# A change to a kernel

A Trainium2 kernel in raw Bass. Each change is traced through the code before it is run; then its result is given, and at the end why.

## The inputs

From the reference program:

~~~python
D_MODEL = 1024
BATCH = 1
SEQ = 512
DEPTH = 2
N_BRANCHES = 4
BRANCH_WIDTH = 256
HEAD_DIM = 64
N_HEADS = BRANCH_WIDTH // HEAD_DIM
N_IDX_HEADS = 4
IDX_DIM = 32
TOPK_MAX = 256
CONV_WIDTH = 3
CHUNK = 128
N_GROUPS = 4
GROUP_DIM = BRANCH_WIDTH // N_GROUPS
Q_BLOCK = 128
PLE_DIM = 256
ROPE_THETA = 10000.0
EPS = 1e-6
IDX_W_SCALE = (N_IDX_HEADS * IDX_DIM) ** -0.5
IN_SPLITS = (
    BRANCH_WIDTH, BRANCH_WIDTH, BRANCH_WIDTH,
    N_IDX_HEADS * IDX_DIM, IDX_DIM, N_IDX_HEADS,
    BRANCH_WIDTH, BRANCH_WIDTH, BRANCH_WIDTH,
    BRANCH_WIDTH, BRANCH_WIDTH, BRANCH_WIDTH,
    BRANCH_WIDTH, BRANCH_WIDTH,
    N_BRANCHES * BRANCH_WIDTH,
    N_BRANCHES * D_MODEL,
)
IN_COLS = sum(IN_SPLITS)
_first_inputs = first_inputs
_narrow_inputs = first_inputs
DEPTH_2 = 1
A_HEADS = 16
A_HEAD_DIM = 64
A_WIDTH = A_HEADS * A_HEAD_DIM
DILATED_PATTERNS = ((128, 1), (512, 4), (2048, 16))
N_BUCKETS = 32
MAX_EXACT = N_BUCKETS // 2
MAX_DISTANCE = 2048
M_HEADS = 4
def setup_inputs(seed=0):
    out = dict(first_inputs(seed))
    for name, value in second_inputs(seed + 1).items():
        if name != "x":
            out[name + "_2"] = value
    return out
def setup_inputs(seed=0):
    import zlib
    import numpy as np
    out = dict(_drawn_inputs(seed))
    spreads = {}
    factors = {}
    for name, (base, spread) in spreads.items():
        noise = np.random.default_rng([zlib.crc32(name.encode()), seed]).standard_normal(out[name].shape)
        drawn = base * np.exp(spread * noise) if base else spread * noise
        out[name] = jnp.asarray(drawn.astype(out[name].dtype))
    for name, factor in factors.items():
        out[name] = (out[name] * factor).astype(out[name].dtype)
    return out
~~~

## The kernel

This version passes the check below. Parts that the changes do not touch are left out, as marked.

~~~python
P = 128
WIDTH = 256
CHUNK = 8 * 260
PROJECTIONS = ["aq", "ak", "idx", "av", "cq", "ck", "cv", "dv", "du", "bc", "bx", "bb", "g1", "g3", "g2", "g0"]
def layer_chunks():
    ch = [("proj", n) for n in PROJECTIONS]
    for d in range(8):
        ch += [("logits", (d, 0)), ("logits", (d, 1)), ("branch", d)]
    ch += [("out", e) for e in range(4)]
    ch += [("ple", 0), ("ple", 1)]
    return ch + [("pgate", e) for e in range(4)]
def attention_chunks():
# ... lines 13 to 24 left out
def build_program(nc, a):
# ... lines 26 to 37 left out
    KT = D // P
    TT = S // P
    W = 256
# ... lines 41 to 47 left out
    CH_B, CH_C, CH_D, CH_E = attention_chunks(), [("xm", 0), ("xm", 1)], head_chunks(0), tail_chunks()
# ... lines 49 to 52 left out
    order = [("ssx", 4), ("rsx", 5)]
    order += [("rotq0", 4), ("rotq1", 5), ("rotk0", 6), ("rotk1", 7), ("roti0", 4), ("roti1", 5)]
# ... lines 55 to 64 stand in the diff
                  (("AO", tt), 7)]
    order += [("ssy", 6), ("rsy", 7)]
# ... lines 67 to 80 left out
        before = None
        def __init__(self, chunks, side, rounds=1):
# ... lines 83 to 103 left out
    MPROJ = Phase(CH_C, order_c, 4)
    MGATE = Phase([], order_g)
    MHEAD = Phase(CH_D, order_d, 4)
    TAIL = Phase(CH_E, order_e)
    now = [LAYERS]
    GROUPS, NCH = LAYERS.groups, LAYERS.n
    ctx = ExitStack()
    with ctx:
# ... lines 112 to 145 left out
        U = place("U", [P, KT, S])
# ... lines 147 to 166 left out
        dvt = place("dvt", [P, TT, W], at=eb + 28672)
        az = place("az", [P, 10 * P], at=eb)
        ws = place("ws", [P, 4, P], at=eb + 8192)
# ... lines 170 to 187 left out
        KB = 1024
# ... lines 189 to 211 left out
        yacc = place("yacc", [P, KT, S], at=R2)
# ... lines 213 to 215 left out
        xch = place("xch", [P, 4, S], at=R2 + 40 * KB)
        pm = place("pm", [P, 10 * P], at=R2 + 48 * KB)
        yh_hi = place("yh_hi", [P, 4, S], F32R, at=R2 + 56 * KB)
# ... lines 219 to 248 left out
        banks = [ctx.enter_context(nc.psum_tensor(f"bank{b}", [P, 512], F32)) for b in range(8)]
        def sem(name):
            return ctx.enter_context(nc.semaphore(name))
# ... lines 252 to 254 left out
        full = [sem(f"full{b}") for b in range(8)]
        emptied = [sem(f"emptied{b}") for b in range(8)]
# ... lines 257 to 265 left out
        conv_ready, conv_tanh, xc_ready = sem("conv_ready"), sem("conv_tanh"), sem("xc_ready")
        stored = [sem("stored0"), sem("stored1")]
        zero_ready = sem("zero_ready")
        g_rows, g_abs, g_ln, g_neg, g_cols, g_em = (sem(n) for n in ("g_rows", "g_abs", "g_ln", "g_neg", "g_cols", "g_em"))
        mh_ready = sem("mh_ready")
        head_in = sem("head_in")
        e_ready, e_exp = sem("e_ready"), sem("e_exp")
        skipped = sem("skipped")
        hn_var, hn_rstd, hn_ready = sem("hn_var"), sem("hn_rstd"), sem("hn_ready")
        zm_tanh = sem("zm_tanh")
        yh_ready, yh_rounded, yh_split = sem("yh_ready"), sem("yh_rounded"), sem("yh_split")
# ... lines 277 to 302 left out
        cw_exp = sem("cw_exp")
# ... lines 304 to 313 left out
        dve_step = sem("dve_step")
# ... lines 315 to 320 stand in the diff
        def wait_full(eng, l, key, back=0):
            b, n = now[0].side[key]
            eng.wait_ge(full[b], l * now[0].nb[b] + (now[0].b0[b] + n + 1 - back * now[0].nb[b]))
            return banks[b]
        def wait_empty(eng, l, key):
            b, n = now[0].side[key]
            eng.wait_ge(emptied[b], l * now[0].nb[b] + (now[0].b0[b] + n))
            return banks[b]
# ... lines 329 to 333 left out
        def acc_full(eng, l, g):
            eng.wait_ge(full[g % 4], acc_count(l, g, 1))
# ... lines 336 to 378 left out
        def second_products(pe, product, weights, act, part, column_sums, spread):
# ... lines 380 to 382 left out
            def logits(i, m, tt):
                out = wait_empty(pe, 0, ("L", m, tt, i))
                rows = slice(64 * (m % 2), 64 * (m % 2) + 64)
# ... lines 386 to 394 left out
            def values(i, m, tt):
# ... lines 396 to 398 left out
                rows = slice(64 * (m % 2), 64 * (m % 2) + 64)
# ... lines 400 to 433 left out
            def tile_step(r, t, step):
# ... lines 435 to 443 left out
                if step == 1:
                    pe.wait_ge(xc_ready, r * 4 + (t + 1))
                    for m, key in ((0, "qm"), (1, "km")):
                        out = wait_empty(pe, r, (key, t))
                        pe.matmul(out[:, :], bd[:, t, m, :], xc[:, u, b, :], start=True, stop=True).then_inc(full[4 + m], 1)
# ... lines 449 to 453 left out
                if step == 3:
# ... lines 455 to 458 left out
                    last.then_inc(full[6], 1)
            now[0] = MGATE
            wait_empty(pe, 0, "gates")
# ... lines 462 to 473 left out
            r = MPROJ.rounds - 1
            for s in range(8):
                part(r, 1, s)
                tile_step(r, s // 4, s % 4)
            for s in range(8):
                tile_step(r, 2 + s // 4, s % 4)
            now[0] = MGATE
            pe.matmul(banks[7][0:8, :], small2[:, 32:40], xT[:, 0, :], start=False, stop=True,
                      skip_group_check=True).then_inc(full[7], 1)
            wait_emptied(pe, 0, "gates")
            out = wait_empty(pe, 0, "f")
            pe.matmul(out[0:4, :], ident[0:8, 4:8], gt[0:8, 0, :], start=True, stop=True).then_inc(full[4], 1)
            out = wait_empty(pe, 0, "cols")
            pe.wait_ge(g_neg, 1)
            for n, t in ((0, 1), (16, 3)):
                for tt in range(TT):
                    last = pe.transpose(out[:, n + 4 * tt:n + 4 * tt + 4], gt[0:4, t, tt * P:(tt + 1) * P], ident[0:4, 0:4])
            last.then_inc(full[5], 1)
            now[0] = MHEAD
            def scores(h, bank):
                out = wait_empty(pe, h, ("sc", bank))
                js = (2, 3) if bank == 2 else (bank,)
                for j in js:
                    o = out[:, WOFF[j] - WOFF[js[0]]:WOFF[j] - WOFF[js[0]] + S - j * P]
                    for e in range(4):
                        last = pe.matmul(o, kh[:, e, j * P:(j + 1) * P], qh[:, e, j * P:S], start=e == 0, stop=e == 3)
                last.then_inc(full[4 + bank], 1)
            def weight_of(j, tt):
                return pm[:, WOFF[j] + (tt - j) * P:WOFF[j] + (tt - j + 1) * P]
            def denominators(h):
# ... lines 504 to 509 left out
                last.then_inc(full[7], 1)
            def numerators(h, tt):
# ... lines 512 to 514 left out
                last.then_inc(full[4 + tt % 2], 1)
            def turn_h(h, tt):
                out = wait_empty(pe, h, ("hT", tt))
                pe.wait_ge(hn_ready, h * 4 + (tt + 1))
                for e in range(4):
                    last = pe.transpose(out[:, e * P:(e + 1) * P], qh[:, tt, e * P:(e + 1) * P], ident)
                last.then_inc(full[6 + tt % 2], 1)
            def head(h):
                for c in range(4):
                    for s in range(8):
                        part(h, c, s)
                        if c == 0 and s == 0:
                            out = wait_empty(pe, h, "M")
                            pe.wait_ge(mh_ready, h + 1)
                            pe.matmul(out[:, :], ones[0:4, :], negM_h[:, :],
                                      start=True, stop=True).then_inc(full[7], 1)
                        if c == 0 and 1 <= s <= 3:
                            if s == 1:
                                pe.wait_ge(head_in, h * 64 + 64)
                            scores(h, s - 1)
                        if c == 1 and s == 6:
                            denominators(h)
                        if c == 2 and s in (0, 1, 3, 4):
                            numerators(h, {0: 0, 1: 1, 3: 2, 4: 3}[s])
                        if c == 3 and 2 <= s <= 5:
                            turn_h(h, s - 2)
                for c in (4, 5):
                    for k in range(4):
# ... lines 543 to 546 left out
                        for n, g in enumerate(MHEAD.groups[c]):
                            if k == 0:
                                acc_empty(pe, h, g)
                            last = product(banks[g % 4][:, :], [(weights(c, k * S + n * P, P), (yh_hi[:, k, :], yh_lo[:, k, :]))],
                                           k == 0, k == 3)
                            if k == 3:
                                last.then_inc(full[g % 4], 1)
            with pe.Fori(0, MHEAD.rounds - 1) as h:
                head(h)
            head(MHEAD.rounds - 1)
            now[0] = TAIL
            for c in range(TAIL.n):
                for s in range(8):
                    part(0, c, s)
# ... lines 561 to 563 left out
        def second_scalar(act, round_weights):
            def evacuate(l, g, dst, func=ACT.Copy, scale=1.0, bias=0.0):
                src = acc_full(act, l, g)
                act.activation(dst, src[:, 0:S], func, scale=scale, bias=bias).then_inc(emptied[g % 4], 1)
            def move(l, key, dst, src, scale=1.0):
                wait_full(act, l, key)
                act.activation(dst, src, ACT.Copy, scale=scale).then_inc(emptied[now[0].side[key][0]], 1)
# ... lines 571 to 574 left out
            for k in range(KT):
                act.wait_ge(h_ready, DEPTH * 16 + k + 1)
                act.activation(h_hi[:, k, :], h2[:, k, :], ACT.Copy).then_inc(h_rounded, 1)
            def exps(i, m, tt):
                wait_emptied(act, 0, ("L", m, tt, i))
                n = (tt + 1) * P
                act.activation(probs2[:, tt % 2, 0:n], probs2[:, tt % 2, 0:n], ACT.Exp, scale=-1.0,
                               bias=small2[:, tt:tt + 1], accum_out=small2[:, 4 + tt:5 + tt]).then_inc(pexp2, 1)
# ... lines 583 to 597 left out
            for c in range(ATTN.n):
                if 3 <= c < 19:
# ... lines 600 to 609 left out
                    rows = slice(64 * (m % 2), 64 * (m % 2) + 64)
# ... lines 611 to 689 left out
            r = MPROJ.rounds - 1
            chunk_moves(r, 0, r, 1)
            chunk_moves(r, 2, None, None)
            def load_head(h):
# ... lines 694 to 702 stand in the diff
            act.wait_ge(g_abs, 1)
# ... lines 704 to 709 stand in the diff
            def head(h, last=False):
                act.wait_ge(head_in, h * 64 + 64)
                for e in range(4):
                    act.activation(xch[:, e, :], xch[:, e, :], ACT.Copy,
# ... lines 714 to 717 left out
                for c in range(2):
                    for b in range(2):
                        g = MHEAD.groups[c][b]
                        src = acc_full(act, h, g)
                        act.activation(qh[:, 2 * b:2 * b + 2, c * W:(c + 1) * W], src[:, :].rearrange("p (t n) -> p t n", t=2),
                                       ACT.Tanh, scale=0.5).then_inc(emptied[g % 4], 1)
                    round_weights(h, c + 2)
                for c in (2, 3):
                    for b in range(2):
                        g = MHEAD.groups[c][b]
                        src = acc_full(act, h, g)
                        act.activation(kh[:, 2 * (c - 2) + b, :], src[:, :], ACT.Tanh, scale=0.5).then_inc(zm_tanh, 1)
                        if c == 2 and b == 1:
                            act.wait_ge(hn_var, h + 1)
                            act.activation(small2[:, 48:52], small2[:, 48:52], ACT.Sqrt).then_inc(hn_rstd, 1)
                    if c == 2:
                        round_weights(h, 4)
                for e in range(4):
                    act.wait_ge(yh_ready, h * 4 + (e + 1))
                    act.activation(yh_hi[:, e, :], xch[:, e, :], ACT.Copy).then_inc(yh_rounded, 1)
                round_weights(h, 5)
                if not last:
                    act.wait_ge(yh_split, h * 4 + 4)
                    load_head(h + 1)
# ... lines 742 to 752 left out
            def round_merged(k):
                act.wait_ge(fm_ready, k + 1)
                act.activation(m_hi[:, k, :], yacc[:, k, :], ACT.Copy).then_inc(h_rounded, 1)
# ... lines 756 to 779 left out
        def second_vector(dve, rstd_of, add_square):
# ... lines 781 to 784 left out
            def link(ins):
                step[0] += 1
                ins.then_inc(dve_step, 1)
                dve.wait_ge(dve_step, step[0])
# ... lines 789 to 887 left out
            wait_full(dve, 0, "gates")
            dve.tensor_scalar(gt[0:8, 0, :], banks[7][0:8, :], bif[:, 0:1], None, ALU.add).then_inc(emptied[7], 1)
            wait_emptied(dve, 0, "gates")
# ... lines 891 to 898 left out
            link(dve.tensor_scalar(negM[:, :], gt[0:4, 2, :], -1.0, None, ALU.mult))
            wait_full(dve, 0, "cols")
            dve.tensor_copy(small2[:, 0:32], banks[5][:, 0:32]).then_inc(emptied[5], 1)
            wait_emptied(dve, 0, "cols")
            for u in range(2):
                dve.wait_ge(stored[u], MPROJ.rounds * 64 + 64)
            link(dve.memset(yacc[:, :, :], 0.0))
            dve.wait_ge(g_em, 1)
            now[0] = MHEAD
            def head(h):
                begin()
                dve.tensor_scalar(negM_h[:, :], negM[:, :], ident[0:4, ds(h, 1)], None, ALU.mult).then_inc(mh_ready, 1)
                src = wait_full(dve, h, "M")
                for j in range(TT):
# ... lines 913 to 929 left out
                dve.tensor_copy(d, banks[7][:, 0:4]).then_inc(emptied[7], 1)
# ... lines 931 to 962 left out
                for tt in range(TT):
                    src = wait_full(dve, h, ("hT", tt))
                    for e in range(4):
                        o = xch[:, e, tt * P:(tt + 1) * P]
                        ins = dve.scalar_tensor_tensor(o, src[:, e * P:(e + 1) * P], par2[:, ds(4 * h + (HEAD_G + e), 1)], o,
                                                       ALU.mult, ALU.add)
                        if e == 3:
                            ins.then_inc(emptied[6 + tt % 2], 1)
                    wait_emptied(dve, h, ("hT", tt))
                silu_z(h, 3, 1)
                for e in range(4):
                    dve.scalar_tensor_tensor(xch[:, e, :], xch[:, e, :], 0.5, kh[:, e, :], ALU.mult, ALU.mult).then_inc(yh_ready, 1)
                for c in (4, 5):
                    for n, g in enumerate(MHEAD.groups[c]):
                        d = 4 * (c - 4) + n
                        src = acc_full(dve, h, g)
                        dve.tensor_tensor(yacc[:, d, :], src[:, :], yacc[:, d, :], ALU.add).then_inc(emptied[g % 4], 1)
                        acc_emptied(dve, h, g)
            def silu_z(h, c, b):
                g = MHEAD.groups[c][b]
                e = 2 * (c - 2) + b
                dve.wait_ge(zm_tanh, h * 4 + (e + 1))
                dve.scalar_tensor_tensor(kh[:, e, :], kh[:, e, :], 1.0, banks[g % 4][:, :], ALU.add, ALU.mult)\
                   .then_inc(emptied[g % 4], 1)
                acc_emptied(dve, h, g)
# ... lines 988 to 993 left out
            for k in range(KT):
                acc_emptied(dve, 0, TAIL.groups[k // 2][k % 2])
                link(dve.scalar_tensor_tensor(yacc[:, k, :], th2[:, k % 4, :], 1.0, yacc[:, k, :], ALU.add, ALU.mult))
                dve.tensor_tensor(yacc[:, k, :], yacc[:, k, :], mrg[:, k, :], ALU.add).then_inc(fm_ready, 1)
# ... lines 998 to 1008 left out
        def second_pool(pool, split_weights):
# ... lines 1010 to 1022 left out
            now[0] = MPROJ
            with pool.Fori(0, MPROJ.rounds) as r:
                split_weights(r, 0)
                split_weights(r, 1)
            now[0] = MHEAD
            def head(h, last=False):
                for c in range(2, 5):
                    split_weights(h, c)
                for e in range(4):
                    split(yh_lo[:, e, :], xch[:, e, :], yh_hi[:, e, :], yh_rounded, h * 4 + (e + 1), yh_split)
# ... lines 1033 to 1076 left out
        def _(pe):
# ... lines 1078 to 1089 left out
            def part(l, c, s):
                kind, i = now[0].chunks[c]
                token_major = i in TOKEN_MAJOR or kind in ("v", "om")
                if s == 0:
                    pe.wait_ge(w_split, split_count(l, c, 0))
                if s == (1 if token_major else 2):
                    pe.wait_ge(w_split, split_count(l, c, 1))
                b = s // 4
                g = now[0].groups[c][b]
                if s % 4 == 0:
                    acc_empty(pe, l, g)
                acc = banks[g % 4]
                if token_major:
                    tt, half = 2 * b + s % 4 // 2, s % 2
                    last = product(acc[:, (tt % 2) * W:(tt % 2 + 1) * W],
                                   [(act(k, slice(tt * P, (tt + 1) * P)), weights(c, k * W, W))
                                    for k in range(4 * half, 4 * half + 4)], half == 0, half == 1)
                else:
                    stride = 260 if i == "idx" else W
                    for k in (2 * (s % 4), 2 * (s % 4) + 1):
                        first = {("proj", "aq"): 0, ("out", 0): 8, ("pgate", 0): 16, ("q", 0): DEPTH * 24,
                                 ("fo", 0): DEPTH * 24 + 8}.get((kind, i))
                        if s < 4 and first is not None:
                            pe.wait_ge(h_split, l * 24 + (first + k + 1))
                        x = {"pa": (y_hi[:, k, :], y_lo[:, k, :]), "fo": (m_hi[:, k, :], m_lo[:, k, :])}.get(kind) or act(k)
                        last = product(acc[:, :], [(weights(c, k * stride + b * P, P), x)], k == 0, k == KT - 1)
                if s % 4 == 3:
                    last.then_inc(full[g % 4], 1)
            def rotate(l, key, mat, src):
                out = wait_empty(pe, l, key)
                pe.matmul(out[:, :], mat, src, start=True, stop=True).then_inc(full[now[0].side[key][0]], 1)
            def index_logits(l, tt):
                n = (tt + 1) * P
                for h in range(4):
                    out = wait_empty(pe, l, ("idx", tt, h))
                    rows = slice(32 * h, 32 * h + 32)
                    pe.matmul(out[:, 0:n], iqk[rows, 0, tt * P:(tt + 1) * P], iqk[rows, 1, 0:n],
                              start=True, stop=True).then_inc(full[4 + h], 1)
            def c_scores(l, h, what):
                rows = slice(64 * (h % 2), 64 * (h % 2) + 64)
                i = h // 2
                for bank in range(3):
                    out = wait_empty(pe, l, (what, h, bank))
                    js = (2, 3) if bank == 2 else (bank,)
                    for j in js:
# ... lines 1135 to 1137 left out
                        if what == "Sx":
                            for jj in range(j, TT):
                                last = pe.matmul(o[:, (jj - j) * P:], upinc_neg if jj == j else ones_neg,
                                                 sp[:, WOFF[jj]:WOFF[jj] + S - jj * P], start=False, stop=jj == TT - 1)
                    last.then_inc(full[4 + bank], 1)
            def c_values(l, h):
                out = wait_empty(pe, l, ("CO", h))
                rows = slice(64 * (h % 2), 64 * (h % 2) + 64)
                for j in range(TT):
# ... lines 1147 to 1163 stand in the diff
                pe.matmul(out[:, 0:(tt + 1) * P], aq[rows, h // 2, tt * P:(tt + 1) * P],
                          ak[rows, h // 2, 0:(tt + 1) * P], start=True, stop=True).then_inc(full[4 + h % 2], 1)
            def a_transpose(l, tt, h):
# ... lines 1167 to 1170 left out
                last.then_inc(full[6], 1)
            def a_values(l, tt, h):
                if h == 0:
                    wait_empty(pe, l, ("AO", tt))
                wait_emptied(pe, l, ("T", tt, h))
                rows = slice(64 * (h % 2), 64 * (h % 2) + 64)
# ... lines 1177 to 1179 left out
                if h == 3:
                    last.then_inc(full[7], 1)
            def side(l, c, s):
# ... lines 1183 to 1190 left out
                if c == 2 and s == 7:
# ... lines 1192 to 1196 left out
                    last.then_inc(full[6], 1)
# ... lines 1198 to 1204 left out
                    index_logits(l, 3 - s // 3)
# ... lines 1206 to 1223 stand in the diff
                        a_logits(l, tt, 0)
# ... lines 1225 to 1240 left out
            def column_sums(l, key, total, count):
# ... lines 1242 to 1245 left out
                last.then_inc(full[now[0].side[key][0]], 1)
            def spread(l, key, diagonal, count):
                out = wait_empty(pe, l, key)
                pe.wait_ge(diag_ready, count)
                pe.matmul(out[:, :], ones, diagonal[:, :], start=True, stop=True).then_inc(full[now[0].side[key][0]], 1)
# ... lines 1251 to 1294 left out
        def _(act):
# ... lines 1296 to 1300 left out
            def round_weights(l, c):
# ... lines 1302 to 1308 left out
                for cols in (slice(0, n // 2), slice(n // 2, n)):
                    act.activation(w_hi[:, slot, cols], w_raw[:, slot, cols], ACT.Copy).then_inc(w_rounded, 1)
# ... lines 1311 to 1315 left out
            def evacuate(l, g, dst, scale=1.0):
                src = acc_full(act, l, g)
                act.activation(dst, src[:, :], ACT.Copy, scale=scale).then_inc(emptied[g % 4], 1)
            def move_side(l, key, dst, src, func=ACT.Copy, scale=1.0):
                wait_full(act, l, key)
                act.activation(dst, src, func, scale=scale).then_inc(emptied[now[0].side[key][0]], 1)
# ... lines 1322 to 1324 left out
            def round_tile(l, k, first, src):
                act.activation(h_hi[:, k, :], src, ACT.Copy).then_inc(h_rounded, 1)
            def a_exp(l, tt, h):
                wait_emptied(act, l, ("L", tt, h))
                n = (tt + 1) * P
                act.activation(probs[:, h % 2, 0:n], probs[:, h % 2, 0:n], ACT.Exp, scale=-1.0,
                               bias=small[:, 24 + h:25 + h], accum_out=small[:, 28 + h:29 + h]).then_inc(pexp, 1)
            def a_move(l, tt, h):
                move_side(l, ("T", tt, h), probT[:, h % 2, 0:(tt + 1) * P], banks[6][:, 0:(tt + 1) * P])
            def index_relu(l, tt):
                for h in range(4):
# ... lines 1336 to 1338 left out
                    move_side(l, ("idx", tt, h), relu[:, h, 0:n], banks[4 + h][:, 0:n], ACT.Relu)
# ... lines 1340 to 1345 stand in the diff
                if c > 12:
                    act.wait_ge(o_f32, l * 8 + 2 * (c - 12))
                act.activation(cvt[:, b, :], src[:, :], ACT.Tanh, scale=0.5).then_inc(th_ready, 1)
            def round_branch(l, c):
                n = int(CH[c][1][1])
                for b in range(2):
                    act.wait_ge(o_f32, l * 8 + (2 * (c - 12) + b + 1))
                    act.activation(o_hi[:, 2 * n + b, :], U[:, 2 * n + b, :], ACT.Copy).then_inc(o_rounded, 1)
# ... lines 1354 to 1359 left out
            with act.Fori(0, DEPTH) as l:
                square_root(l, 1, small[:, 44:48])
                for k in range(KT):
                    act.wait_ge(h_ready, l * 16 + (k + 1))
                    round_tile(l, k, 0, U[:, k, :])
# ... lines 1365 to 1371 stand in the diff
                        for bank in range(3):
# ... lines 1373 to 1379 left out
                        act.activation(az[:, :], az[:, :], ACT.Ln, bias=1.0).then_inc(z_ln, 1)
                    if 12 <= c:
                        tt = c - 12
                        a_exp(l, tt, 0)
                        a_exp(l, tt, 1)
                        a_move(l, tt, 0)
                        a_exp(l, tt, 2)
                        a_move(l, tt, 1)
                    dst = {"aq": raw[:, 0:2, :], "ak": raw[:, 2:4, :], "idx": raw[:, 4:6, :], "cq": cq, "ck": ck,
                           "du": U[:, 6:8, :], "bc": U[:, 2:4, :]}.get(name)
                    if name in TOKEN_MAJOR:
# ... lines 1391 to 1403 stand in the diff
                                acc_emptied(act, l, g)
                        gate_tanh(l, c, 0)
                        a_exp(l, tt, 3)
                        a_move(l, tt, 2)
                        a_move(l, tt, 3)
# ... lines 1409 to 1424 stand in the diff
                round_branch(l, 15)
                for d in range(KT):
                    c = 16 + 3 * d
                    for n in range(4):
# ... lines 1429 to 1432 left out
                        act.activation(th[:, n, :], src[:, :], ACT.Tanh, scale=0.5,
                                       bias=pcur[:, BM + 8 * n + d:BM + 8 * n + d + 1]).then_inc(emptied[g % 4], 1)
                        if n % 2:
                            round_weights(l, c + n // 2 + 2)
                    if d == 2:
                        act.wait_ge(p_in, l * 16 + 16)
                        for i in range(2):
                            act.activation(pT_hi[:, i, :], ptok[:, i, :], ACT.Copy).then_inc(pt_rounded, 1)
# ... lines 1441 to 1446 left out
                for c in range(40, 44):
                    for b, g in enumerate(GROUPS[c]):
                        e = 2 * (c - 40) + b
                        src = acc_full(act, l, g)
                        act.activation(U[:, e, :], src[:, :], ACT.Copy).then_inc(emptied[g % 4], 1)
# ... lines 1452 to 1473 left out
        def _(dve):
# ... lines 1475 to 1524 left out
            def link(ins):
                steps[0] += 1
                ins.then_inc(dve_step, 1)
                dve.wait_ge(dve_step, steps[0])
# ... lines 1529 to 1559 left out
            def top_keys(tt, rounds=range(P // 8)):
                n = (tt + 1) * P
                kp = keep[:, KOFF[tt]:KOFF[tt] + n]
                top8 = small[:, 36:44]
                for r in rounds:
                    link(dve.max(top8, kp))
                    link(dve.match_replace(kp, top8, kp, MARK))
                if rounds[-1] == P // 8 - 1:
                    link(dve.tensor_scalar(kp, kp, -3.1e38, NEG, ALU.is_gt, ALU.mult))
# ... lines 1569 to 1587 left out
            def d_weights(l):
                dve.wait_ge(ws_in, l * 16 + 16)
                dve.tensor_tensor(ws[:, :, :], ws[:, :, :], trilT.unsqueeze(1).broadcast_to((P, 4, P)),
                                  ALU.mult).then_inc(ws_ready, 1)
            def d_output(l):
                for g in GROUPS[8]:
                    acc_emptied(dve, l, g)
                for i in range(2):
# ... lines 1596 to 1602 stand in the diff
                return [(WOFF[j], WOFF[j] - WOFF[js[0]], S - j * P) for j in js]
            def c_softplus(l, h):
                dve.wait_ge(z_ln, l * 4 + (h + 1))
                for bank in range(3):
                    n = (512, 384, 384)[bank]
                    o = WOFF[bank]
                    dve.scalar_tensor_tensor(sp[:, o:o + n], banks[4 + bank][:, 0:n], 0.0, az[:, o:o + n],
                                             ALU.max, ALU.add).then_inc(emptied[4 + bank], 1)
                for bank in range(3):
                    wait_emptied(dve, l, ("Z", h, bank))
                for j in range(TT):
                    ins = dve.tensor_tensor(sp[:, WOFF[j]:WOFF[j] + P], sp[:, WOFF[j]:WOFF[j] + P], trisT, ALU.mult)
                    if j == 3:
                        ins.then_inc(sp_ready, 1)
            def c_weights(l, h):
                for bank in range(3):
                    src = wait_full(dve, l, ("Sx", h, bank))
                    n = (512, 384, 384)[bank]
                    o = WOFF[bank]
                    dve.tensor_scalar(wt[:, o:o + n], src[:, 0:n], 0.0, None, ALU.min).then_inc(emptied[4 + bank], 1)
                for bank in range(3):
                    wait_emptied(dve, l, ("Sx", h, bank))
                for j in range(TT):
                    ins = dve.tensor_tensor(wt[:, WOFF[j]:WOFF[j] + P], wt[:, WOFF[j]:WOFF[j] + P], trisT_add, ALU.add)
                    if j == 3:
                        ins.then_inc(cw_ready, 1)
            def b_gate_x(l):
                for g in GROUPS[9]:
                    acc_emptied(dve, l, g)
                for b, g in enumerate(GROUPS[10]):
                    src = acc_full(dve, l, g)
                    dve.tensor_tensor(U[:, 2 + b, :], U[:, 2 + b, :], src[:, :], ALU.mult).then_inc(emptied[g % 4], 1)
                    acc_emptied(dve, l, g)
            def b_conv(l):
                for b in range(2):
                    y, o = U[:, 2 + b, :], cvt[:, b, :]
                    w = [pcur[:, CW + 2 * k + b:CW + 2 * k + b + 1] for k in range(3)]
                    link(dve.tensor_scalar(o, y, w[2], pcur[:, CB + b:CB + b + 1], ALU.mult, ALU.add))
                    link(dve.scalar_tensor_tensor(o[:, 1:S], y[:, 0:S - 1], w[1], o[:, 1:S], ALU.mult, ALU.add))
                    link(dve.scalar_tensor_tensor(o[:, 2:S], y[:, 0:S - 2], w[0], o[:, 2:S], ALU.mult, ALU.add))
                for b, g in enumerate(GROUPS[11]):
                    src = acc_full(dve, l, g)
                    dve.tensor_tensor(U[:, 2 + b, :], cvt[:, b, :], src[:, :], ALU.mult).then_inc(emptied[g % 4], 1)
                    acc_emptied(dve, l, g)
# ... lines 1647 to 1657 left out
            def a_norm(l, tt, h):
                n = (tt + 1) * P
                dve.wait_ge(pexp, l * 16 + (4 * tt + h + 1))
                link(dve.reciprocal(small[:, 32 + h:33 + h], small[:, 28 + h:29 + h]))
                dve.tensor_scalar(probs[:, h % 2, 0:n], probs[:, h % 2, 0:n], small[:, 32 + h:33 + h], None,
                                  ALU.mult).then_inc(pn_ready, 1)
            def gate(l, c, b):
                n, g = int(CH[c][1][1]), GROUPS[c][b]
                dve.wait_ge(th_ready, l * 8 + (2 * (c - 12) + b + 1))
                dve.scalar_tensor_tensor(cvt[:, b, :], cvt[:, b, :], 1.0, banks[g % 4][:, :], ALU.add, ALU.mult)\
                   .then_inc(emptied[g % 4], 1)
                acc_emptied(dve, l, g)
                o = U[:, 2 * n + b, :]
                dve.scalar_tensor_tensor(o, o, 0.5, cvt[:, b, :], ALU.mult, ALU.mult).then_inc(o_f32, 1)
            with dve.Fori(0, DEPTH) as l:
# ... lines 1673 to 1692 left out
                top_keys(3)
                top_keys(2, range(0, 5))
                c_softplus(l, 0)
# ... lines 1696 to 1717 stand in the diff
                    a_max(l, tt, 1)
                    a_norm(l, tt, 0)
                    a_max(l, tt, 2)
                    a_norm(l, tt, 1)
# ... lines 1722 to 1733 stand in the diff
                    elif c == 14:
                        gate(l, c, 0)
                        a_norm(l, tt, 3)
                    else:
                        gate(l, c, 0)
# ... lines 1739 to 1887 left out
def host_constants():
# ... lines 1889 to 1900 left out
    part, col = i[:, None], i[None, :]
# ... lines 1902 to 1932 left out
~~~

## The check

Each version is built for the chip and then run in the instruction-level simulator with its race detector on. The run must end, and the outputs must be finite and agree with the reference within bounds. A version can fail by a data race, a semaphore race, a deadlock, NaN or inf, wrong values, a read of memory that it has not written, or a refusal by the build. The simulator fills memory that was never written with NaN and refuses most reads of bytes that still belong to an earlier tile.

## Change 1, to the kernel above

~~~diff
--- before.py
+++ after.py
@@ -55,10 +55,11 @@
     order += [("iw", 6)]
     order += [(("idx", tt, h), 4 + h) for tt in (3, 2, 1) for h in range(4)]
     for h in range(4):
-        if h == 2:
-            order += [(("dmix", 0), 4), (("dmix", 1), 5)]
         order += [(("Z", h, j), 4 + j) for j in range(3)]
-        order += [(("Sx", h, j), 4 + j) for j in range(3)] + [(("CO", h), 7)]
+        order += [(("CO", h - 1), 7)] if h else []
+        order += [(("dmix", 0), 7), (("dmix", 1), 7)] if h == 3 else []
+        order += [(("Sx", h, j), 4 + j) for j in range(3)]
+    order += [(("CO", 3), 7)]
     for tt in range(4):
         order += [(("L", tt, 0), 4), (("L", tt, 1), 5), (("T", tt, 0), 6), (("L", tt, 2), 4),
                   (("T", tt, 1), 6), (("L", tt, 3), 5), (("T", tt, 2), 6), (("T", tt, 3), 6),
@@ -315,6 +316,7 @@
         act_step = sem("act_step")
         y_out = sem("y_out")
         block = ctx.enter_context(nc.Block())
+        SUM_AT = 6
         WOFF = [0, 4 * P, 7 * P, 9 * P]
         KOFF = {3: 0, 2: 4 * P, 1: 7 * P}
         G_PRE, G_POST, BM, CW, CB = 0, 8, 16, 48, 54
@@ -694,9 +696,6 @@
                 for dst, src in ((qh, q_s), (kh, k_s), (xch, xc_s)):
                     act.dma_start(dst[:, :, :], src[:, ds(4 * h, 4), :]).then_inc(head_in, 16)
                 act.dma_start(vh[:, :, :], v_s[:, :, ds(h * S, S)]).then_inc(head_in, 16)
-            for u in range(2):
-                act.wait_ge(stored[u], MPROJ.rounds * 64 + 64)
-            load_head(0)
             now[0] = MGATE
             wait_full(act, 0, "f")
             act.activation(gt[0:4, 1, :], banks[4][0:4, :], ACT.Abs).then_inc(g_abs, 1)
@@ -704,6 +703,9 @@
             act.activation(gt[0:4, 1, :], gt[0:4, 1, :], ACT.Exp, scale=-1.0).then_inc(g_abs, 1)
             act.wait_ge(g_abs, 2)
             act.activation(gt[0:4, 1, :], gt[0:4, 1, :], ACT.Ln, bias=1.0).then_inc(g_ln, 1)
+            for u in range(2):
+                act.wait_ge(stored[u], MPROJ.rounds * 64 + 64)
+            load_head(0)
             wait_emptied(act, 0, "cols")
             act.activation(small2[:, 16:32], small2[:, 16:32], ACT.Exp).then_inc(g_em, 1)
             now[0] = MHEAD
@@ -1147,17 +1149,16 @@
                     last = pe.matmul(out[rows, j * P:S], cv[:, j, 64 * h:64 * h + 64],
                                      wt[:, WOFF[j]:WOFF[j] + S - j * P], start=j == 0, stop=j == TT - 1)
                 last.then_inc(full[7], 1)
-            def d_mix(l):
+            def d_mix(l, i):
                 pe.wait_ge(ws_ready, l + 1)
                 pe.wait_ge(vn_ready, l + 1)
-                for i in range(2):
-                    out = wait_empty(pe, l, ("dmix", i))
-                    for g in (2 * i, 2 * i + 1):
-                        rows = slice(64 * (g % 2), 64 * (g % 2) + 64)
-                        for tt in range(TT):
-                            last = pe.matmul(out[rows, tt * P:(tt + 1) * P], dvt[:, tt, 64 * g:64 * g + 64],
-                                             ws[:, g, :], start=True, stop=True)
-                    last.then_inc(full[4 + i], 1)
+                out = wait_empty(pe, l, ("dmix", i))
+                for g in (2 * i, 2 * i + 1):
+                    rows = slice(64 * (g % 2), 64 * (g % 2) + 64)
+                    for tt in range(TT):
+                        last = pe.matmul(out[rows, tt * P:(tt + 1) * P], dvt[:, tt, 64 * g:64 * g + 64],
+                                         ws[:, g, :], start=True, stop=True)
+                last.then_inc(full[7], 1)
             def a_logits(l, tt, h):
                 out = wait_empty(pe, l, ("L", tt, h))
                 rows = slice(64 * (h % 2), 64 * (h % 2) + 64)
@@ -1206,18 +1207,18 @@
                 if 8 <= c < 12:
                     h = c - 8
                     if s == 0:
-                        if h == 2:
-                            d_mix(l)
                         if h == 0:
                             for g in (GROUPS[5] + GROUPS[6]):
                                 acc_emptied(pe, l, g)
                         c_scores(l, h, "Z")
-                    if s == 4:
+                    if h == 3 and s in (3, 5):
+                        d_mix(l, s // 4)
+                    if s == SUM_AT:
                         pe.wait_ge(sp_ready, l * 4 + (h + 1))
                         c_scores(l, h, "Sx")
-                    if s == 7:
-                        pe.wait_ge(cw_exp, l * 4 + (h + 1))
-                        c_values(l, h)
+                if 9 <= c < 13 and s == 1:
+                    pe.wait_ge(cw_exp, l * 4 + (c - 8))
+                    c_values(l, c - 9)
                 if 12 <= c < 16:
                     tt = c - 12
                     if s == 0:
@@ -1340,6 +1341,11 @@
             def c_exp(l, h):
                 act.wait_ge(cw_ready, l * 4 + (h + 1))
                 act.activation(wt[:, :], wt[:, :], ACT.Exp).then_inc(cw_exp, 1)
+            def c_out(l, c):
+                if 9 <= c < 13:
+                    h = c - 9
+                    rows = slice(64 * (h % 2), 64 * (h % 2) + 64)
+                    move_side(l, ("CO", h), U[rows, 4 + h // 2, :], banks[7][rows, :])
             def gate_tanh(l, c, b):
                 g = GROUPS[c][b]
                 src = acc_full(act, l, g)
@@ -1365,7 +1371,9 @@
                 for c in range(16):
                     name = CH[c][1]
                     g0, g1 = GROUPS[c]
-                    if c == 9:
+                    if 9 <= c < 13:
+                        c_exp(l, c - 9)
+                    if c == 10:
                         square_root(l, 2, small[:, 16:20])
                     if 8 <= c < 12:
                         h = c - 8
@@ -1391,13 +1399,15 @@
                         t = {"av": av, "cv": cv, "dv": dvt}[name]
                         for b in range(2):
                             evacuate(l, GROUPS[c][b], t[:, 2 * b:2 * b + 2, :].rearrange("p t n -> p (t n)"))
+                            if b == 0:
+                                c_out(l, c)
                     elif dst is not None:
                         for b in range(2):
                             if c == 4:
                                 index_relu(l, 3 - b)
-                            if 8 <= c < 12 and b == 1:
-                                c_exp(l, c - 8)
                             evacuate(l, GROUPS[c][b], dst[:, b, :], scale=0.125 if name in ("aq", "cq") else 1.0)
+                            if b == 0:
+                                c_out(l, c)
                     elif c >= 12:
                         if c == 12:
                             for g in GROUPS[11]:
@@ -1409,16 +1419,10 @@
                         move_side(l, ("AO", tt), U[:, 0:2, tt * P:(tt + 1) * P],
                                   banks[7][:, 0:2 * P].rearrange("p (i t) -> p i t", i=2))
                         gate_tanh(l, c, 1)
-                    else:
-                        c_exp(l, c - 8)
                     if name == "idx":
                         move_side(l, "iw", small[:, 0:16], banks[6][:, 0:16], scale=(4 * 32) ** -0.5)
                     if c == 4:
                         index_relu(l, 1)
-                    if 8 <= c < 12:
-                        h = c - 8
-                        rows = slice(64 * (h % 2), 64 * (h % 2) + 64)
-                        move_side(l, ("CO", h), U[rows, 4 + h // 2, :], banks[7][rows, :])
                     round_weights(l, c + 2)
                     if c >= 13:
                         round_branch(l, c - 1)
@@ -1596,7 +1600,7 @@
                     src = wait_full(dve, l, ("dmix", i))
                     bias = bsp[:, ds(l, 1), i, :].broadcast_to((P, TT, P))
                     dve.tensor_tensor(rt[:, i, :].rearrange("p (t c) -> p t c", t=TT),
-                                      src[:, :].rearrange("p (t c) -> p t c", t=TT), bias, ALU.add).then_inc(emptied[4 + i], 1)
+                                      src[:, :].rearrange("p (t c) -> p t c", t=TT), bias, ALU.add).then_inc(emptied[7], 1)
                     wait_emptied(dve, l, ("dmix", i))
                     link(dve.tensor_tensor(U[:, 6 + i, :], rt[:, i, :], U[:, 6 + i, :], ALU.mult))
             def z_pieces(js):
@@ -1696,22 +1700,22 @@
                 top_keys(2, range(5, 7))
                 c_weights(l, 0)
                 layer_norm(l)
-                top_keys(1, range(0, 2))
+                top_keys(1, range(0, 3))
                 c_softplus(l, 1)
+                top_keys(2, range(7, 9))
+                c_weights(l, 1)
+                d_weights(l)
+                top_keys(1, range(3, 8))
+                c_softplus(l, 2)
                 layer_norm_apply(l)
-                c_weights(l, 1)
-                top_keys(1, range(2, 5))
-                d_weights(l)
+                c_weights(l, 2)
+                b_gate_x(l)
+                top_keys(1, range(8, 13))
+                c_softplus(l, 3)
                 d_output(l)
-                c_softplus(l, 2)
-                top_keys(2, range(7, 9))
-                c_weights(l, 2)
-                top_keys(1, range(5, 9))
-                b_gate_x(l)
-                c_softplus(l, 3)
                 top_keys(2, range(9, 11))
                 c_weights(l, 3)
-                top_keys(1, range(9, 13))
+                top_keys(1, range(13, 16))
                 for c in range(12, 16):
                     tt = c - 12
                     a_max(l, tt, 0)
@@ -1722,12 +1726,15 @@
                     a_max(l, tt, 3)
                     a_norm(l, tt, 2)
                     if c == 12:
-                        top_keys(1, range(13, 16))
+                        a_norm(l, tt, 3)
+                        b_conv(l)
                         top_keys(2, range(11, 13))
-                        b_conv(l)
-                    if c == 13:
+                        gate(l, c, 0)
+                    elif c == 13:
+                        a_norm(l, tt, 3)
                         top_keys(2, range(13, 16))
-                    if c == 15:
+                        gate(l, c, 0)
+                    elif c == 15:
                         a_norm(l, tt, 3)
                         wait_emptied(dve, l, ("AO", tt))
                         gate(l, c, 0)
~~~

### Trace

1. The diff, hunk by hunk.
- `order`: `CO` of head h-1 now follows Z of head h on bank 7. `dmix` 0 and 1 move from banks 4/5 to bank 7 at h=3. `CO` 3 comes last.
- `SUM_AT = 6`: a constant.
- `load_head(0)` and the `stored` waits move on the ACT queue behind the three gate activations.
- `d_mix(l, i)`: one half per call, increments `full[7]`.
- PE `side`: `d_mix` at c=11, s=3 and 5; Sx at s=6; `c_values(l, c - 9)` at s=1 of c=9..12.
- New ACT helper `c_out`: moves `("CO", c-9)` from bank 7 to `U[rows, 4 + h // 2, :]`, increments `emptied[7]`.
- ACT chunk loop: `c_exp` at the top of c=9..12; `square_root(l, 2, ...)` at c=10.
- ACT evacuation: `c_out` added in the token-major and `dst is not None` branches; the old `else: c_exp` and the old `CO` move are removed.
- `d_output`: increments `emptied[7]`.
- DVE: reordered top-key rounds, softplus, weights, norm, gate and output calls.

2. Side order on bank 7. After the earlier users (`rotk1` and the `idx` entries of head 3), the sequence is CO0, CO1, CO2, dmix0, dmix1, CO3, the four AO, then `rsy`. PE issues CO0 at c=9 s=1, CO1 at c=10 s=1, CO2 at c=11 s=1, dmix0 at c=11 s=3 (3//4=0), dmix1 at s=5 (5//4=1), CO3 at c=12 s=1. Does the issue order match? It does. The counts come from `now[0].side[key]`, and `full[7]` in `c_values` and `d_mix` agrees with bank 7. The DVE increment for `dmix` is also `emptied[7]`.

3. Banks 4 to 6. Z0, Sx0, Z1, Sx1 and so on match c_scores at s=0 and s=6. With `dmix` gone from 4 and 5, each later Z waits for the preceding Sx, emptied by `c_weights`. These keys close.

4. Is `wt` safe now that the values product is a chunk later? For head 1, `c_weights(l, 1)` first does `wait_full(dve, l, ("Sx", 1, bank))`. Sx1 is issued at c=9 s=6, behind CO0 at c=9 s=1. The Trainium skill states in its TensorE page that matmuls start and complete in program order, so a full Sx1 means CO0 has finished reading `wt`. The exp before CO0 is ordered by `cw_exp`. This closes. `sp` closes too: `c_softplus(l, 1)` follows `c_weights(l, 0)`, which waited for Sx0.

5. Is `az` overwritten too early? ACT at c=9 first runs `c_exp(l, 0)`, whose wait on `cw_ready` comes after `c_softplus(l, 0)` on DVE. The Z work of head 1 comes after it. The reader has finished.

6. ACT removals and replacements. The old code moved one CO for every c in 8..11, unconditionally after the branches. The new `c_out` must run at c=9, 10, 11 and 12. Is it called at each?
- Chunk names: c=9 is "bc", c=10 "bx", c=11 "bb", c=12 "g1".
- The calls stand in two places: under `if name in TOKEN_MAJOR`, whose dict holds only "av", "cv", "dv"; and under `elif dst is not None`, whose dict holds "aq", "ak", "idx", "cq", "ck", "du", "bc".
- c=9: dst is `U[2:4]`, so after b=0 `c_out(l, 9)` moves CO0.
- c=10: "bx" is in neither dict, and c is below 12, so no branch runs. The old `else` is deleted.
- c=11: "bb" is the same.
- c=12: the `elif c >= 12` branch has `acc_emptied`, `gate_tanh`, `a_exp`, `a_move`, the AO move and `gate_tanh`, with no `c_out`.
Could a left-out line hold the call? `c_out` is a new name defined by this diff, and left-out lines are unchanged. The hunk offsets there (+8, then +10 at both edges) leave no room for another edit. So CO1, CO2 and CO3 are never moved.

7. The effect in layer 0, with n0 the index of CO0 on bank 7. CO0's `wait_empty` needs `emptied[7]` at n0, which the idx moves supply. ACT's move at c=9 brings it to n0+1. CO1 at c=10 s=1 needs n0+1 and passes. CO2 at c=11 s=1 needs n0+2. The remaining increments of `emptied[7]` in the layer are `d_output` and the AO move. `d_output` waits on `("dmix", 0)`, which PE issues at c=11 s=3, behind the blocked wait. The AO move waits for `a_values` from c=12. Nothing can supply n0+2.

8. State of the other engines at that point. PE has issued Z3 at c=11 s=0. DVE completes `c_softplus(l, 3)` once ACT gives `z_ln`, then stops in `d_output` on `full[7]`. ACT runs c=10 and c=11, then `c_exp(l, 3)` at c=12 waits for `cw_ready` 4, which needs Sx3 at c=11 s=6. All three stand on the PE's wait. It is a closed circle.

9. Can DVE stall before that? `layer_norm` runs before `c_softplus(l, 1)`; ACT's square root at c=10 comes after `c_exp(l, 1)`, which needs `c_weights(l, 1)`, later than `layer_norm`. `layer_norm_apply` comes after `c_softplus(l, 2)`, whose Ln ACT issues after the square root. `b_gate_x` needs GROUPS[10], accumulated through c=10 s=7, and `U[2+b]` from c=9. Both come before the blocked PE wait. No earlier stall or race shows in printed lines.

10. The later parts: `load_head(0)` still precedes `head_in` use, with the same `stored` waits. It belongs to the second layer phase, never reached. The DVE branches at c=12..15 also lie after the stop.

11. Weighing: the missing `c_out` calls at c=10, 11 and 12 are certain on every schedule and met first in layer 0 at c=11 s=1. The stale `U[.., 4:6, :]` rows would be a wrong-value fault, but the wait for `emptied[7]` comes before any such read. The forecast is a hang with PE waiting on `emptied[7]`, DVE on `full[7]` and ACT on `cw_ready`.

Verdict before the run: it deadlocks (chance of passing: 3 in 100).

### Result

The version deadlocked.

~~~text
DeadlockException: Deadlock detected!
simulate(): machine quiescent with 24 timeline(s) still parked — deadlock:
  Core 0: PE waits for ACT, ACT waits for PE.
  The program has branches, so an instruction said to be still to come may never run.
  Core 0: PE is stuck at I-2061 (Matmult, kernel.py:1149): emptied7 (Sem119) is 6 and must be >= 7. ACT I-8692 (Activation, kernel.py:1322) adds 1 on each pass of its loop, and ACT is stuck in that loop at I-8903; 36 more instructions would add to it.
  Core 0: ACT is stuck at I-8903 (Activation, kernel.py:1311): full3 (Sem107) is 6 and must be >= 7. PE I-1092 (Matmult, kernel.py:1085) adds 1 on each pass of its 
~~~

## Trying a fix

Steps 6 and 7 found it: PE at `c_values` lacks the seventh `emptied7`; ACT lacks the seventh `full3`. The cut message omits DVE. `c_out` is missing at c=10..12; before `a_exp` it frees bank 7 earliest. Separately, c=12's `a_norm` 3 precedes `b_conv`, which ACT's `a_exp` 3 awaits.

~~~diff
--- before.py
+++ after.py
@@ -1387,4 +1387,6 @@
                         act.wait_ge(act_step, l * 16 + (4 * h + 4))
                         act.activation(az[:, :], az[:, :], ACT.Ln, bias=1.0).then_inc(z_ln, 1)
+                    if 10 <= c < 13:
+                        c_out(l, c)
                     if 12 <= c:
                         tt = c - 12
@@ -1727,6 +1729,6 @@
                     a_norm(l, tt, 2)
                     if c == 12:
+                        b_conv(l)
                         a_norm(l, tt, 3)
-                        b_conv(l)
                         top_keys(2, range(11, 13))
                         gate(l, c, 0)
~~~

Each `CO` now has one move, so CO2, `dmix` and the `AO` products can follow on bank 7. CO3 needs only `c_exp(l, 3)`, which ACT runs first. With `b_conv` ahead of `a_norm` 3, ACT passes its `GROUPS[11]` wait before `a_exp` 3. The risks are left-out placements that might overlap `wt` with attention buffers, and the moved `load_head(0)`; neither shows in printed lines, so a pass is likely. Chance of passing: 80 in 100.

The patched version passed the check.

The run confirms both hunks together; the `b_conv` swap was not run alone, and the patched version was not run on a chip. The patch cures the stop, giving up the change's order of `a_norm` 3 before `b_conv` at c = 12; moving ACT's `a_exp` 3 ahead of its `GROUPS[11]` wait could keep it. "Earliest" is false: at c = 10 and 11 the call follows the Z work. "CO3 needs only `c_exp(l, 3)`" omits the emptying of `dmix` 1.

## Why change 1 failed

The deciding rule is in `wait_empty`: it needs every earlier use of the bank emptied. Before the change, an unconditional `move_side` for c = 8 to 11 supplied that for `CO`. A chip would hang too, since the increment is missing in the program; the Trainium skill lists unsatisfiable semaphore waits as a cause of hangs. Not run there.

The second fault follows from queue order: a wait may not stand ahead of work that its own producer awaits. DVE's `b_conv` formerly preceded `a_norm` 3 at c = 12.

The trace in hindsight. The forecast of a hang was right, and step 6 decided it. Step 7 carried it to CO2.

Step 8 is false in "`c_exp(l, 3)` at c=12 waits for `cw_ready` 4": the message has ACT stopped on `full3`, at the `w_hi` copy of `round_weights`. If that is the call at c = 11, which is likely but rests on left-out lines, "ACT runs c=10 and c=11" is false too, since ACT never finishes c = 11. Step 11 repeats it with "ACT on `cw_ready`".

Step 7 is false in "The remaining increments of `emptied[7]` in the layer are `d_output` and the AO move": `("rsy", 7)` is also a bank 7 user, though later in `order`.

Step 10 set the DVE branches at c = 12 to 15 aside as lying after the stop, and so did not look at the second circle between `a_norm` 3 and `b_conv`. The pass shows that no further fault stops the patched version. DVE's stop in `d_output` is not confirmed by the printed part of the message, and the choice of layer 0 rests on inference.

To carry over. When an unconditional evacuation is moved into branches chosen by chunk name, list every chunk of its range and the branch it takes. One chunk that takes no branch, as at c = 10 and 11, or a branch without the evacuation, as at c = 12, leaves the bank full, and a later `wait_empty` that counts on that evacuation hangs. Then trace the code past the first stop, where a second circle of waits may lie.
